# A change to a kernel

A Trainium2 kernel in raw Bass. Each change is traced through the code before it is run; then its result is given, and at the end why.

## The inputs

From the reference program:

~~~python
D_MODEL = 1024
BATCH = 1
SEQ = 512
DEPTH = 1
D_MIX = D_MODEL
D_S5 = D_MIX // 2
S5_GROUP = 16
N_S5_GROUPS = D_S5 // S5_GROUP
S5_STATE = 64
D_GDN = D_MIX - D_S5
GDN_HEAD_DIM = 128
N_GDN_HEADS = D_GDN // GDN_HEAD_DIM
CONV_WIDTH = 4
CHUNK = 64
D_IN = D_S5 + 4 * D_GDN + 2 * N_GDN_HEADS
N_EXPERT_GROUPS = 4
EXPERTS_PER_GROUP = 8
N_EXPERTS = N_EXPERT_GROUPS * EXPERTS_PER_GROUP
TOP_K_IN_GROUP = 2
D_EXPERT = D_MODEL // 4
N_MOD = 6
EPS = 1e-6
DEPTH_2 = 2
N_META = 16
BLOCK = 128
PAD = BLOCK - N_META
D_RNN = D_MODEL
LRU_BLOCKS = 8
LRU_BS = D_RNN // LRU_BLOCKS
LRU_C = 8.0
CONV_A = 4
N_Q_HEADS = 16
N_KV_HEADS = 2
HEAD_DIM = 64
Q_PER_KV = N_Q_HEADS // N_KV_HEADS
WINDOW = 128
Q_DIM = N_Q_HEADS * HEAD_DIM
KV_DIM = N_KV_HEADS * HEAD_DIM
EVEN_IN = 2 * D_RNN + Q_DIM + 2 * KV_DIM
EVEN_MIX = D_RNN + Q_DIM
D_SSM = 2 * D_MODEL
SSD_HEADDIM = 64
SSD_HEADS = D_SSM // SSD_HEADDIM
SSD_GROUPS = 8
SSD_HPG = SSD_HEADS // SSD_GROUPS
SSD_STATE = 128
CONV_C = 4
def setup_inputs(seed=0):
    out = dict(first_inputs(seed))
    for name, value in second_inputs(seed + 1).items():
        if name != "x":
            out[name + "_2"] = value
    return out
def setup_inputs(seed=0):
    import zlib
    import numpy as np
    out = dict(_drawn_inputs(seed))
    spreads = {}
    factors = {'norm1_g': 3.403,
     'lam_re': 64.0,
     'log_step': 101.464,
     's5_b_re': 158.568,
     's5_b_im': 150.832,
     's5_c_re': 167.456,
     's5_c_im': 157.536,
     'w_glu': 2.837,
     'b_glu': 64.0,
     'gdn_norm_g': 3.889,
     'l0_lru_b_a_2': 33.578,
     'l0_lru_b_x_2': 8.0,
     'l0_ffn_conv_b_2': 5.375,
     'l1_ssm_conv_b_2': 7.726,
     'l1_ffn_conv_b_2': 8.0,
     'norm2_g': 6.214,
     'lam_im': 35.304}
    for name, (base, spread) in spreads.items():
        noise = np.random.default_rng([zlib.crc32(name.encode()), seed]).standard_normal(out[name].shape)
        drawn = base * np.exp(spread * noise) if base else spread * noise
        out[name] = jnp.asarray(drawn.astype(out[name].dtype))
    for name, factor in factors.items():
        out[name] = (out[name] * factor).astype(out[name].dtype)
    return out
~~~

## The kernel

This version passes the check below. Parts that the changes do not touch are left out, as marked.

~~~python
from contextlib import ExitStack
import numpy as np
import concourse.bass as bass
from concourse import mybir
F32 = mybir.dt.float32
I32 = mybir.dt.int32
U32 = mybir.dt.uint32
ALU = mybir.AluOpType
ACT = mybir.ActivationFunctionType
AX = mybir.AxisListType.X
P = 128
WORK = 29990
D = 1024
DT = D // P
SEQ = 512
# ... lines 16 to 22 left out
CHUNKS = SEQ // P
LEVELS = 7
# ... lines 25 to 33 stand in the diff
Q_HEADS = 16
HEAD = 64
# ... lines 36 to 41 left out
WSLOTS = 4
UNIT = 16 * P
# ... lines 44 to 66 left out
DOWN_K = FF // 2
# ... lines 68 to 75 left out
PCOL, _n = {}, 0
# ... lines 77 to 82 left out
CCOL, _n = {}, 0
# ... lines 84 to 113 left out
def program(nc, a):
    with ExitStack() as ctx:
# ... lines 116 to 118 left out
        def sem(name):
            if name not in sems:
                sems[name] = ctx.enter_context(nc.semaphore(name))
            return sems[name]
        h = sb("h", DT, T2)
        u = sb("u", DT, T2)
        ring = sb("ring", WSLOTS, UNIT)
# ... lines 126 to 132 left out
        work = sb("work", WORK)
        ps = ctx.enter_context(nc.psum_tensor("ps", [P, 8, 512], F32))
        def at(off, *shape):
            n = int(np.prod(shape))
            v = work[:, off:off + n]
            if len(shape) == 1:
                return v
            names = " ".join(f"d{i}" for i in range(len(shape)))
            return v.rearrange(f"p ({names}) -> p {names}", **{f"d{i}": s for i, s in enumerate(shape)})
        def pcol(name, i=0, n=1):
            return par[:, PCOL[name] + i:PCOL[name] + i + n]
        def ccol(name, i=0, n=1):
            return con[:, CCOL[name] + i:CCOL[name] + i + n]
        ident, ones, upto, eps = ccol("ident", 0, P), ccol("ones", 0, P), ccol("upto", 0, P), ccol("eps")
        def pair(q, half=0, n=512):
# ... lines 148 to 152 left out
        cz = at(0, DT, 63)
# ... lines 154 to 191 left out
        v_new = at(F1 + 16896, HEADS, P)
        dtmp = tmp[:, 0, 0:SEQ].rearrange("p (h n) -> p h n", h=HEADS)
# ... lines 194 to 208 stand in the diff
        r1 = [at(R0 + 976 + 4 * n, CHUNKS) for n in range(12)]
# ... lines 210 to 220 stand in the diff
        k_fm = at(12672, 2, T2)
        v_fm = at(13728, T2)
# ... lines 223 to 237 left out
        T0 = 27392
        xdd = at(T0, 2, 4, HEAD)
# ... lines 240 to 246 stand in the diff
        cdec = [at_u(2048 + 512 * n, 512).rearrange("p (h n) -> p h n", h=4) for n in range(2)]
        xdt = [at_u(3072 + 256 * n, 256).rearrange("p (h n) -> p h n", h=4) for n in range(2)]
# ... lines 249 to 253 left out
        def _(sp):
            def load_unit(n, slot, waits=True):
                if waits:
                    name, count = ENDED[n - WSLOTS]
                    sp.wait_ge(sem(name), count)
                sp.dma_start(ring[:, slot, :], a["stream"][n]).then_inc(sem(f"unit_loaded{slot}"), 16)
# ... lines 260 to 263 left out
            def stream_rest(stage):
                n0, units = U0[stage] + WSLOTS, dict((s[0], s[1]) for s in STAGES)[stage] - WSLOTS
                trips = max(units, 0) // WSLOTS
                if trips > 1 and stage != "in1":
                    per = ENDED[n0][1] - ENDED[n0 - WSLOTS][1]
                    with sp.Fori(0, trips) as i:
                        for j in range(WSLOTS):
                            slot = (n0 + j) % WSLOTS
                            sp.wait_ge(sem("tile_done"), i * per + ENDED[n0 + j - WSLOTS][1])
                            sp.dma_start(ring[:, slot, :], a["stream"][i * WSLOTS + (n0 + j)]
                                         ).then_inc(sem(f"unit_loaded{slot}"), 16)
# ... lines 275 to 278 left out
            sp.dma_start(par[:, :], a["params"]).then_inc(sem("inputs_loaded"), 16)
            sp.dma_start(con[:, :], a["consts"]).then_inc(sem("inputs_loaded"), 16)
            sp.dma_start(h[:, :, META:T2], a["x_fm"]).then_inc(sem("inputs_loaded"), 16)
            sp.dma_start(s5w, a["s5"]).then_inc(sem("inputs_loaded"), 16)
            sp.dma_start(wgate, a["w_gates"].rearrange("p (k n) -> p k n", k=DT)).then_inc(sem("inputs_loaded"), 16)
            sp.dma_start(wrouter[:, :, :], a["w_router"].rearrange("p (k n) -> p k n", k=DT)).then_inc(sem("inputs_loaded"), 16)
            sp.dma_start(h[:, :, 0:META], a["meta_fm"]).then_inc(sem("inputs_loaded"), 16)
            sp.dma_start(wdt[:, :, :], a["w_dt"].rearrange("p (k n) -> p k n", k=DT)).then_inc(sem("inputs_loaded"), 16)
            stream_first("mod1")
            stream_rest("mod1")
# ... lines 289 to 329 stand in the diff
            for stage in ("out0", "up0", "down0", "in2", "out2", "up2", "down2"):
                stream_first(stage)
                stream_rest(stage)
            for k in range(DT):
                sp.wait_ge(sem("h_updated"), 3 * DT + k + 1)
                sp.dma_start(a["out"][:, k, :], h[:, k, META:T2]).then_inc(sem("out_stored"), 16)
            sp.wait_ge(sem("out_stored"), 16 * DT)
        INPUTS = 16 * 8
        @block.tensor
        def _(pe):
# ... lines 340 to 355 left out
            def sums(count, k, first, last, ncols, half_cols, ready=None):
                pe.wait_ge(sem("squares_ready"), count)
# ... lines 358 to 375 left out
            def mod_turned(count, tiles, bank):
                pe.wait_ge(sem("mod_copied"), count)
# ... lines 378 to 396 left out
            m.then_inc(sem("gates_done"), 1)
# ... lines 398 to 439 left out
            pe.matmul(ps[:, 3, 480:496], ones, gate, start=True, stop=True).then_inc(sem("csum_done"), 1)
            pe.wait_ge(sem("qk_ready"), 8)
            pe.wait_ge(sem("silu_qkv"), 12)
            pe.wait_ge(sem("csum_read"), 1)
# ... lines 444 to 529 left out
            pe.wait_ge(sem("mix1_ready"), 8)
# ... lines 531 to 542 left out
            for c in range(CHUNKS):
                for s in range(2):
                    if c >= 1:
                        pe.wait_ge(sem("xtok_read"), 2 * c + s - 1)
                    for k in range(4):
                        m = pe.transpose(ps[:, 2 + s, k * P:(k + 1) * P], u[:, 4 * s + k, c * P:(c + 1) * P], ident)
                    m.then_inc(sem("xtok_done"), 1)
            pe.wait_ge(sem("chosen_ready"), 1)
            for c in range(CHUNKS):
                for j in range(c + 1):
                    pe.matmul(ps[:, 1, 32 * c:32 * c + 32], ones if j < c else ccol("strict", 0, P), r32[5][:, j, :],
                              start=(j == 0), stop=(j == c))
# ... lines 555 to 617 stand in the diff
                    pe.wait_ge(sem("moe_added"), k - 1)
                for c in range(CHUNKS):
                    m = pe.transpose(ps[:, k % 2, c * P:(c + 1) * P], moe[:, c, k * P:(k + 1) * P], ident)
# ... lines 621 to 655 left out
            def scores(n):
# ... lines 657 to 660 left out
                for e in range(2):
                    rows = slice(64 * e, 64 * e + 64)
# ... lines 663 to 716 left out
            def ffn(up, down, n, normed):
# ... lines 718 to 730 left out
                for t in range(DT):
# ... lines 732 to 734 left out
                    for s in range(2):
                        for k in range(FF):
                            slot = (n0 + 2 * t + k // DOWN_K) % WSLOTS
# ... lines 738 to 750 left out
            with pe.Fori(0, 6) as i:
# ... lines 752 to 756 left out
            for c, (lo, cnt) in enumerate(CH2):
# ... lines 758 to 770 stand in the diff
                c, g = SSD[n]
# ... lines 772 to 785 left out
            def ssd_out(n):
# ... lines 787 to 794 left out
                for e in range(4):
                    out = ps[64 * (e % 2):64 * (e % 2) + 64, 4 + n % 2, P * (e // 2):P * (e // 2) + cnt]
                    pe.matmul(out, xdt[n % 2][0:cnt, e, :], decay2[n % 2][0:cnt, e, 0:cnt], start=True, stop=(c == 0),
                              tile_position=(0, 64 * (e % 2)))
                    if c:
                        pe.matmul(out, st2[:, 4 * g + e, :], cdec[n % 2][:, e, 0:cnt], start=False, stop=True,
                                  tile_position=(0, 64 * (e % 2)))
# ... lines 802 to 824 left out
        def _(act):
# ... lines 826 to 832 left out
            def norm_root(n, ncols, banks=None):
# ... lines 834 to 836 left out
                if ncols > 512:
                    act.activation(halves(rs[:, 0:ncols]), ps[:, 6:8, 0:HALF], ACT.Sqrt, bias=eps, scale=1.0 / D
                                   ).then_inc(sem("root_ready"), 1)
                else:
# ... lines 841 to 847 stand in the diff
            act.activation(s5s[:, 0, :], pcol("log_step", 0, 16), ACT.Exp).then_inc(sem("s5_step"), 1)
            act.wait_ge(sem("s5_angle"), 1)
            act.activation(s5s[:, 6, :], s5s[:, 5, :], ACT.Exp)
# ... lines 851 to 865 left out
            for j in range(16):
# ... lines 867 to 874 left out
                else:
                    act.activation(z1[:, j - 12, :], pair(q), ACT.Silu).then_inc(sem("tile_read"), 1)
                if 1 <= j < 13:
                    act.wait_ge(sem("conv_done"), j)
                    act.activation(qkv[:, j - 1, :], qkv[:, j - 1, :], ACT.Silu).then_inc(sem("silu_qkv"), 1)
# ... lines 880 to 892 left out
            act.activation(sp2, sp2, ACT.Exp).then_inc(sem("softplus_exp"), 1)
            act.wait_ge(sem("softplus_one"), 1)
            act.activation(sp3, sp3, ACT.Ln)
            act.activation(sp4[:, 0:HEADS], pcol("a_log", 0, HEADS), ACT.Exp).then_inc(sem("softplus_ln"), 1)
# ... lines 897 to 899 left out
            for t in range(NS5):
                act.wait_ge(sem("tile_done"), Q0["glu"] + t + 1)
                if t:
                    act.wait_ge(sem("mix1_ready"), t)
# ... lines 904 to 908 left out
            act.activation(etail, etail, ACT.Exp).then_inc(sem("gate_exps"), 1)
            for c in range(CHUNKS):
                act.wait_ge(sem("diff_ready"), c + 1)
                act.activation(dtmp, dtmp, ACT.Exp).then_inc(sem("decay_ready"), 1)
# ... lines 913 to 927 left out
            def out_root(c):
                act.wait_ge(sem("squares_used"), 16 + c + 1)
                if c:
                    act.wait_ge(sem("mix1_ready"), NS5 + c)
# ... lines 932 to 944 left out
            for c in range(CHUNKS):
                for s in range(2):
# ... lines 947 to 991 stand in the diff
            act.activation(lam8[:, 2, :], lam8[:, 2, :], ACT.Ln).then_inc(sem("softplus_ln"), 1)
# ... lines 993 to 1105 left out
            def ssm_silu(t):
# ... lines 1107 to 1109 left out
                act.activation(x, x, ACT.Silu).then_inc(sem("ssm_silu"), 1)
# ... lines 1111 to 1119 left out
            act.activation(sb2, sb2, ACT.Exp).then_inc(sem("softplus_exp"), 1)
            act.wait_ge(sem("softplus_one"), 3)
            act.activation(sc2, sc2, ACT.Ln)
            act.activation(egt2[:, 0, :], pcol("a_log2", 0, SSD_H), ACT.Exp).then_inc(sem("softplus_ln"), 1)
            act.wait_ge(sem("tail_arg"), 1)
            act.activation(tail2, tail2, ACT.Exp)
            act.activation(egt2, gt2_, ACT.Exp).then_inc(sem("tail_ready"), 1)
            SSD = [(c, g) for c in range(len(CH2)) for g in range(SSD_G)]
            for n, (c, g) in enumerate(SSD):
# ... lines 1129 to 1133 left out
                act.activation(eg2[n % 2][:, :, 0:cnt], bank[:, :, 0:cnt], ACT.Exp).then_inc(sem("ssd_eg"), 1)
                act.wait_ge(sem("ssd_diff"), n + 1)
                d = decay2[n % 2][0:cnt, :, 0:cnt]
                act.activation(d, d, ACT.Exp).then_inc(sem("ssd_decay"), 1)
# ... lines 1138 to 1156 left out
        def _(dve):
            def ts(out, x, s1, s2, op0, op1=None):
                return dve.tensor_scalar(out, x, s1, s2, op0, op1) if op1 is not None else dve.tensor_scalar(out, x, s1, None, op0)
            def tt(out, x, y, op):
                return dve.tensor_tensor(out, x, y, op)
            def stt(out, x, s, y, op0, op1):
                return dve.scalar_tensor_tensor(out=out, in0=x, scalar=s, in1=y, op0=op0, op1=op1)
            mul, add, sub, lo_, hi_ = ALU.mult, ALU.add, ALU.subtract, ALU.min, ALU.max
            def norm_apply(n, gain, src, dst, ncols, shift=None):
# ... lines 1166 to 1168 left out
                if shift is None:
                    for k in range(DT):
                        stt(dst(k), src(k), gain(k), rs[:, 0:ncols], mul, mul).then_inc(sem("normed"), 1)
                else:
                    stt(dst(0), src(0), gain(0), rs[:, 0:ncols], mul, mul)
                    for k in range(DT):
# ... lines 1175 to 1177 left out
                        ts(dst(k), dst(k), shift(k), None, add).then_inc(sem("normed"), 1)
                dve.drain().then_inc(sem("norm_applied"), 1)
            def conv(out, buf, taps, w, bias, ncols):
# ... lines 1181 to 1183 left out
                else:
                    ts(out, buf[:, n:n + ncols], w(n), bias, mul, add)
                for t in range(n - 1, -1, -1):
                    dve.drain()
                    m = stt(out, buf[:, t:t + ncols], w(t), out, mul, add)
                return m
            def log1p_args(x, m, e):
                ts(m, x, 0.0, None, hi_)
# ... lines 1192 to 1199 stand in the diff
            dve.wait_ge(sem("inputs_loaded"), INPUTS)
            S = lambda n: s5s[:, n, :]
# ... lines 1202 to 1219 left out
            ts(S(4), S(4), -1.0, float(np.float32(np.pi / 2)), mul, add).then_inc(sem("s5_angle"), 1)
# ... lines 1221 to 1341 left out
            dve.wait_ge(sem("gates_done"), 1)
# ... lines 1343 to 1363 left out
                tt(mix[:, t, :], y5[:, t, :], sig, mul).then_inc(sem("mix1_ready"), 1)
            dve.wait_ge(sem("csum_done"), 1)
            dve.wait_ge(sem("beta_ready"), 1)
            dve.tensor_copy(csum, ps[:, 3, 448:464])
            dve.tensor_copy(gtot, ps[:, 3, 480:496]).then_inc(sem("csum_read"), 1)
# ... lines 1369 to 1374 left out
            for c in range(CHUNKS):
# ... lines 1376 to 1382 left out
                ts(dtmp, dtmp, 0.0, None, lo_).then_inc(sem("diff_ready"), 1)
# ... lines 1384 to 1405 left out
            for v in range(LEVELS):
                for c in range(CHUNKS):
# ... lines 1408 to 1410 left out
                    tt(y_inv[:, c], y_inv[:, c], heads(b + 1), sub).then_inc(sem("inverse_ready"), 1)
                dve.drain()
            dve.memset(state[0], 0.0).then_inc(sem("state_ready"), 1)
            dve.wait_ge(sem("rows_zeroed"), 16)
            def out_normed(c):
# ... lines 1416 to 1422 left out
                tt(mix[:, NS5:, tok], mix[:, NS5:, tok], z1[:, :, tok], mul).then_inc(sem("mix1_ready"), 1)
            for c in range(CHUNKS):
# ... lines 1425 to 1427 left out
                tt(v_new, val[:, c], heads(4), sub).then_inc(sem("v_new_ready"), 1)
# ... lines 1429 to 1448 left out
            lg, le = logit[:, :, 0:GROUPS], logit[:, :, GROUPS:]
            over = lambda x, n: x.unsqueeze(2).broadcast_to([P, CHUNKS, n])
            const = lambda name, n: ccol(name, 0, n).unsqueeze(1).broadcast_to([P, CHUNKS, n])
            def first_max(x, n, rank, m, one, t, r):
                dve.tensor_reduce(m, x, AX, hi_)
                dve.drain()
                tt(t, x, over(m, n), ALU.is_equal)
# ... lines 1456 to 1458 left out
                dve.tensor_reduce(r, t, AX, hi_)
# ... lines 1460 to 1466 stand in the diff
            eight = lambda x: x.unsqueeze(3).broadcast_to([P, CHUNKS, GROUPS, 8])
            by_group = lambda x: x.rearrange("p c (g e) -> p c g e", g=GROUPS)
            tt(by_group(r32[0]), by_group(le), eight(r4[0]), mul)
            dve.drain()
            tt(by_group(r32[0]), by_group(r32[0]), eight(r4[2]), add)
            dve.drain()
            first_max(r32[0], EXPERTS, "exp_rank", r1[2], r32[1], r32[4], r1[1])
            dve.drain()
# ... lines 1475 to 1486 stand in the diff
            dve.drain()
            dve.reciprocal(r1[7], r1[4])
            dve.drain()
            tt(r1[8], r1[7], r1[6], mul)
            dve.wait_ge(sem("places_done"), 1)
# ... lines 1492 to 1514 stand in the diff
            dve.drain()
            dve.tensor_reduce(slots[:, 0:CHUNKS], r32[0], AX, add)
# ... lines 1517 to 1562 stand in the diff
            log1p_args(L(3), L(0), L(1)).then_inc(sem("softplus_arg"), 1)
            dve.wait_ge(sem("softplus_exp"), 2)
            ts(L(2), L(1), 1.0, None, add)
            dve.drain()
            stt(L(3), L(2), -1.0, L(1), add, sub)
# ... lines 1568 to 1578 left out
            for c in range(CHUNKS):
# ... lines 1580 to 1582 left out
                stt(moe[:, c, :], y2[:, c, :], r1[8][:, c:c + 1], moe[:, c, :], mul, add).then_inc(sem("moe_ready"), 1)
# ... lines 1584 to 1596 left out
            def lru_tail(i):
# ... lines 1598 to 1602 left out
                stt(t_lru[:, b, :], r_lru[:, b, :], 1.0, t_lru[:, b, :], add, mul).then_inc(sem("lru_square"), 1)
# ... lines 1604 to 1632 left out
            for n in range(len(ATT) + 1):
                if n < len(ATT):
# ... lines 1635 to 1649 left out
                    ts(st(1), st(0), -1.0, None, mul).then_inc(sem("max_ready"), 1)
# ... lines 1651 to 1692 left out
            with dve.Fori(0, SSD_X) as i:
                for j in range(2):
                    dve.wait_ge(sem("tile_read"), i * 2 + (q0 + j + 3))
                    conv_dyn(xbc[:, bass.ds(i * 2 + j, 1), :].rearrange("p o n -> p (o n)"), pad[j], CONV_C,
                             PCOL["ssm_w"] + j, 2 * SSD_X, PCOL["ssm_b"] + j, i * 2).then_inc(sem("ssm_conv"), 1)
# ... lines 1698 to 1704 stand in the diff
            dve.wait_ge(sem("softplus_exp"), 3)
            ts(sc2, sb2, 1.0, None, add)
            dve.drain()
            stt(sa2, sc2, -1.0, sb2, add, sub)
# ... lines 1709 to 1712 left out
            tt(sc2, sc2, sa2, sub)
            dve.drain()
# ... lines 1715 to 1723 stand in the diff
            ts(tail2, tail2, 0.0, None, lo_).then_inc(sem("tail_arg"), 1)
            SSD = [(c, g) for c in range(nc5) for g in range(SSD_G)]
            def ssd_mask(n):
# ... lines 1727 to 1730 left out
                tt(d, d, cbm[0:cnt, b, 0:cnt].unsqueeze(1).broadcast_to([cnt, 4, cnt]), mul).then_inc(sem("ssd_dve"), 1)
# ... lines 1732 to 1774 left out
            for g in range(SSD_G):
# ... lines 1776 to 1778 left out
                for e in range(2):
                    x = xbc[:, 2 * g + e, :]
                    stt(x, x, pcol("gate_norm", 2 * g + e), groot[g % 2], mul, mul).then_inc(sem("mix2_ready"), 1)
# ... lines 1782 to 1784 left out
        def _(pool):
# ... lines 1786 to 1811 left out
            pool.wait_ge(sem("slots_ready"), 1)
            pool.wait_ge(sem("xtok_read"), 8)
            pool.wait_ge(sem("rows_zeroed"), 16)
# ... lines 1815 to 1822 stand in the diff
                                        ).then_inc(sem("rows_gathered"), 16)
# ... lines 1824 to 1849 left out
def _stream(a):
    pairs = [t for i in range(FF) for t in (i, FF + i)]
    w0 = a["l0_w_in_2"]
# ... lines 1853 to 1855 left out
    w0 = np.concatenate([w0[:, :kv], *kdup, w0[:, kv + P:kv + 2 * P]], 1)
# ... lines 1857 to 1872 left out
def _params(a):
    pairs = np.array([t for i in range(FF) for t in (i, FF + i)])
    rows = lambda v: np.broadcast_to(np.asarray(v).reshape(1, -1), (P, np.asarray(v).size))
# ... lines 1876 to 1896 left out
def _s5(a):
    b, c = np.zeros((2, P, 4, P), np.float32), np.zeros((2, P, S5_TILES, 32), np.float32)
    for n, (wb, wc) in enumerate((("s5_b_re", "s5_c_re"), ("s5_b_im", "s5_c_im"))):
        wb, wc = a[wb][0], a[wc][0]
        for g in range(32):
            j, r = g // 2, g % 2
            row = 32 * (j % 4) + 16 * r
# ... lines 1904 to 1939 left out
~~~

## The check

Each version is built for the chip and then run in the instruction-level simulator with its race detector on. The run must end, and the outputs must be finite and agree with the reference within bounds. A version can fail by a data race, a semaphore race, a deadlock, NaN or inf, wrong values, a read of memory that it has not written, or a refusal by the build. The simulator fills memory that was never written with NaN and refuses most reads of bytes that still belong to an earlier tile.

## Change 1, to the kernel above

~~~diff
--- before.py
+++ after.py
@@ -25,9 +25,20 @@
 EXPERTS = 32
 GROUPS = 4
 D_EXPERT = 256
-FREE = 1
-BLOCKS = (2 * SEQ + EXPERTS * (P - 1)) // P
-PAIRS = BLOCKS // 2
+MROWS = 64
+MSLOTS = 5
+OVER = 16
+MSTEPS = [kind for _ in range(8) for kind in (0, 0, 1)]
+MBASE, MEXPERTS = [], []
+for _s, _over in enumerate(MSTEPS):
+    _n = MSTEPS[:_s].count(_over)
+    MBASE.append(EXPERTS * MROWS + P * _n if _over else P * _n)
+    MEXPERTS.append((2 * _n, 2 * _n + 1))
+MROWS_ALL = EXPERTS * MROWS + OVER * MROWS
+def moe_slot(n):
+    return n % MSLOTS
+def moe_loads(n):
+    return sum(1 for m in range(n + 1) if m % MSLOTS == n % MSLOTS and not MSTEPS[m // 2])
 CONV_C = 4
 CONV_F = 3
 LRU = 8
@@ -194,15 +205,18 @@
         egb = tmp[:, 1, 0:SEQ].rearrange("p (h n) -> p h n", h=HEADS)
         wrouter = sb("wrouter", DT, GROUPS + EXPERTS)
         zeros = at(F1 + 16896, 512)
-        xtok = at(0, CHUNKS, D)
-        mw = [at(4096 + 3 * UNIT * p, 3 * UNIT) for p in range(2)]
-        xb = [at(16384 + D * p, D) for p in range(2)]
-        xbt = [at(18432 + D * p, DT, P) for p in range(2)]
-        yb = [at(20480 + D * p, D) for p in range(2)]
-        silu_b = at(22528, 2, D_EXPERT)
-        h_b = at(23040, 2, D_EXPERT)
-        ht_b = at(23552, 2, P)
-        R0 = 23808
+        xtok = ring[:, 0:2, :].rearrange("p s n -> p (s n)").rearrange("p (c n) -> p c n", c=CHUNKS)
+        mw = [at(4096 + 3 * UNIT * n, 3 * UNIT) for n in range(4)]
+        mw.append(ring[:, 0:3, :].rearrange("p s n -> p (s n)"))
+        uf = u[:, :, :].rearrange("p k n -> p (k n)")
+        xb = [uf[:, D * p:D * (p + 1)] for p in range(2)]
+        xbt = [uf[:, D * (2 + p):D * (3 + p)].rearrange("p (k n) -> p k n", k=DT) for p in range(2)]
+        yb = [at(D * p, D) for p in range(2)]
+        silu_b = at(2048, 2, D_EXPERT)
+        h_b = at(2560, 2, D_EXPERT)
+        ht_b = at(3072, 2, P)
+        ocmp = at(3328, OVER, EXPERTS)
+        R0 = 28672
         logit = at(R0, CHUNKS, GROUPS + EXPERTS)
         r32 = [at(R0 + 144 + 128 * n, CHUNKS, EXPERTS) for n in range(6)]
         r4 = [at(R0 + 912 + 16 * n, CHUNKS, GROUPS) for n in range(4)]
@@ -210,11 +224,11 @@
         e32 = [at(R0 + 1024 + 32 * n, EXPERTS) for n in range(6)]
         slots = at(R0 + 1216, 2 * CHUNKS)
         slot_id = at(R0 + 1224, 2 * CHUNKS).bitcast(U32)
-        eid = at(R0 + 1232, P).bitcast(I32)
-        ecol = at(R0 + 1360, 2)
+        orank = at(R0 + 1232, OVER)
+        over_id = at(R0 + 1248, OVER).bitcast(U32)
         y1, y2, moe = at(4096, CHUNKS, D), at(8192, CHUNKS, D), at(12288, CHUNKS, D)
-        rows_in = nc.dram_tensor("rows_in", (BLOCKS * P, D), F32).ap()
-        rows_out = nc.dram_tensor("rows_out", (BLOCKS * P, D), F32).ap()
+        rows_in = nc.dram_tensor("rows_in", (MROWS_ALL, D), F32).ap()
+        rows_out = nc.dram_tensor("rows_out", (MROWS_ALL, D), F32).ap()
         wdt = sb("wdt", DT, SSD_H)
         mix0 = at(0, 2 * LRU, T2)
         q_fm = at(8448, Q_TILES, T2)
@@ -240,7 +254,6 @@
         b_tok = at(T0 + 512, 2, P)
         cbm = at(T0 + 768, 2, P)
         dt2, da2, cs2, gt2_, tail2, egt2, sa2, sb2, sc2 = [at(T0 + 1024 + 160 * n, len(CH2), SSD_H) for n in range(9)]
-        uf = u[:, :, :].rearrange("p k n -> p (k n)")
         at_u = lambda off, n: uf[:, off:off + n]
         decay2 = [at_u(512 * n, 512).rearrange("p (h n) -> p h n", h=4) for n in range(2)]
         eg2 = [at_u(1024 + 512 * n, 512).rearrange("p (h n) -> p h n", h=4) for n in range(2)]
@@ -289,41 +302,35 @@
             for stage in ("in1", "glu"):
                 stream_first(stage)
                 stream_rest(stage)
-            sp.wait_ge(sem("zeros_ready"), 1)
+            sp.wait_ge(sem("zeroed"), 2)
             sp.dma_start(rows_in.rearrange("(p r) n -> p (r n)", p=P).rearrange("p (m n) -> p m n", n=512),
-                         zeros.unsqueeze(1).broadcast_to([P, 2 * BLOCKS, 512])).then_inc(sem("rows_zeroed"), 16)
+                         zeros.unsqueeze(1).broadcast_to([P, MROWS_ALL * D // P // 512, 512])).then_inc(sem("rows_zeroed"), 16)
             stream_first("out1")
+            def load_expert(n):
+                s, kind = n // 2, MSTEPS[n // 2]
+                rows = a["experts"][MEXPERTS[s][n % 2] * P:(MEXPERTS[s][n % 2] + 1) * P, :]
+                slot = moe_slot(n)
+                if n >= MSLOTS:
+                    sp.wait_ge(sem("gu_done"), (n - MSLOTS) // 2 + 1)
+                sp.dma_start(mw[slot][:, 0:2 * UNIT], rows[:, 0:2 * UNIT]).then_inc(sem(f"gu_loaded{slot}"), 16)
+                if n >= MSLOTS:
+                    sp.wait_ge(sem("dn_done"), (n - MSLOTS) // 2 + 1)
+                sp.dma_start(mw[slot][:, 2 * UNIT:], rows[:, 2 * UNIT:]).then_inc(sem(f"dn_loaded{slot}"), 16)
+            def load_rows(s):
+                if s >= 2:
+                    sp.wait_ge(sem("xt_done"), s - 1)
+                sp.dma_start(xb[s % 2], rows_in[MBASE[s]:MBASE[s] + P, :]).then_inc(sem(f"rows_loaded{s % 2}"), 16)
+            sp.wait_ge(sem("mix1_ready"), 8)
+            for n in range(4):
+                load_expert(n)
+            sp.wait_ge(sem("rows_scattered"), 16 * 8)
+            for s in range(len(MSTEPS)):
+                load_rows(s)
+                if s >= 2 and not MSTEPS[s]:
+                    load_expert(2 * s)
+                    load_expert(2 * s + 1)
+            sp.wait_ge(sem("dn_done"), len(MSTEPS) - 1)
             stream_first("in0")
-            sp.wait_ge(sem("expert_ids"), 1)
-            def load_rows(b, p):
-                sp.dma_start(xb[p], rows_in[bass.ds(b * P, P), :]).then_inc(sem(f"rows_loaded{p}"), 16)
-            def expert_rows(b):
-                expert = sp.value_load(eid[0:1, bass.ds(b, 1)], min_val=0, max_val=EXPERTS - 1)
-                return a["experts"][bass.ds(expert * P, P), :]
-            def load_gate_up(rows, p):
-                sp.dma_start(mw[p][:, 0:2 * UNIT], rows[:, 0:2 * UNIT]).then_inc(sem(f"gu_loaded{p}"), 16)
-            def load_down(rows, p):
-                sp.dma_start(mw[p][:, 2 * UNIT:], rows[:, 2 * UNIT:]).then_inc(sem(f"dn_loaded{p}"), 16)
-            first, second = expert_rows(0), expert_rows(1)
-            load_gate_up(first, 0)
-            sp.wait_ge(sem("rows_scattered"), 16 * 8)
-            load_rows(0, 0)
-            load_rows(1, 1)
-            load_down(first, 0)
-            load_gate_up(second, 1)
-            load_down(second, 1)
-            def load_block(b, p):
-                sp.wait_ge(sem("xt_done"), b - 1)
-                load_rows(b, p)
-                rows = expert_rows(b)
-                sp.wait_ge(sem("gu_done"), b - 1)
-                load_gate_up(rows, p)
-                sp.wait_ge(sem("dn_done"), FREE + b - 1)
-                load_down(rows, p)
-            with sp.Fori(1, PAIRS) as i:
-                for p in range(2):
-                    load_block(i * 2 + p, p)
-            load_block(BLOCKS - 1, 0)
             sp.wait_ge(sem("moe_added"), DT)
             sp.dma_start(w_lru, a["w_lru"].rearrange("p (m k n) -> p m k n", m=2, k=LRU)).then_inc(sem("lru_loaded"), 16)
             stream_rest("in0")
@@ -555,63 +562,62 @@
             for j in range(CHUNKS):
                 m = pe.matmul(ps[:, 1, 128:160], ones, r32[5][:, j, :], start=(j == 0), stop=(j == CHUNKS - 1))
             m.then_inc(sem("places_done"), 1)
-            pe.wait_ge(sem("ecol_ready"), 1)
-            pe.matmul(ps[0:1, 5, 0:P], ecol[:, 0:1], ident, start=True, stop=True).then_inc(sem("erow_done"), 1)
-            pe.wait_ge(sem("erow_read"), 1)
-            def rows_turned(b, p, wload):
-                pe.wait_ge(sem(f"rows_loaded{p}"), wload)
-                if b is not None:
-                    pe.wait_ge(sem("xt_read"), b)
+            def rows_turned(s):
+                p = s % 2
+                pe.wait_ge(sem(f"rows_loaded{p}"), 16 * (s // 2 + 1))
+                if s:
+                    pe.wait_ge(sem("xt_read"), s)
                 for k in range(DT):
                     m = pe.transpose(ps[:, 2 + k // 4, k % 4 * P:(k % 4 + 1) * P], xb[p][:, k * P:(k + 1) * P], ident)
                 m.then_inc(sem("xt_done"), 1)
-            def gate_up(b, p, wload, waits=True):
-                pe.wait_ge(sem("xt_read"), b + 1)
-                pe.wait_ge(sem(f"gu_loaded{p}"), wload)
-                if waits:
-                    pe.wait_ge(sem("hidden_ready"), FREE + b - 1)
+            def gate_up(s):
+                p = s % 2
+                pe.wait_ge(sem("xt_read"), s + 1)
+                for n in (2 * s, 2 * s + 1):
+                    if MSTEPS[s]:
+                        pe.wait_ge(sem(f"over_loaded{n % 2}"), 16 * (MSTEPS[:s].count(1) + 1))
+                    else:
+                        pe.wait_ge(sem(f"gu_loaded{moe_slot(n)}"), 16 * moe_loads(n))
+                if s >= 2:
+                    pe.wait_ge(sem("hidden_ready"), s - 1)
                 for k in range(DT):
-                    m = pe.matmul(ps[:, p, :], xbt[p][:, k, :], mw[p][:, k * 512:(k + 1) * 512],
-                                  start=(k == 0), stop=(k == DT - 1))
+                    for e in range(2):
+                        m = pe.matmul(ps[64 * e:64 * e + 64, p, :], xbt[p][:, k, 64 * e:64 * e + 64],
+                                      mw[moe_slot(2 * s + e)][:, k * 512:(k + 1) * 512],
+                                      start=(k == 0), stop=(k == DT - 1), tile_position=(0, 64 * e))
                 m.then_inc(sem("gu_done"), 1)
-            def hidden_turned(b, p):
-                pe.wait_ge(sem("hidden_ready"), FREE + b + 1)
-                pe.wait_ge(sem("ht_read"), FREE + b)
+            def hidden_turned(s):
+                pe.wait_ge(sem("hidden_ready"), s + 1)
+                if s:
+                    pe.wait_ge(sem("ht_read"), s)
                 for k in range(2):
-                    m = pe.transpose(ps[:, 4, k * P:(k + 1) * P], h_b[:, p, k * P:(k + 1) * P], ident)
+                    m = pe.transpose(ps[:, 4, k * P:(k + 1) * P], h_b[:, s % 2, k * P:(k + 1) * P], ident)
                 m.then_inc(sem("ht_done"), 1)
-            def down(b, p, wload):
-                pe.wait_ge(sem("ht_read"), FREE + b + 1)
-                pe.wait_ge(sem(f"dn_loaded{p}"), wload)
-                pe.wait_ge(sem("dn_read"), FREE + b)
-                for s in range(2):
+            def down(s):
+                pe.wait_ge(sem("ht_read"), s + 1)
+                if not MSTEPS[s]:
+                    for n in (2 * s, 2 * s + 1):
+                        pe.wait_ge(sem(f"dn_loaded{moe_slot(n)}"), 16 * moe_loads(n))
+                if s:
+                    pe.wait_ge(sem("dn_read"), s)
+                for half in range(2):
                     for k in range(2):
-                        m = pe.matmul(ps[:, 5 + s, :], ht_b[:, k, :],
-                                      mw[p][:, 2 * UNIT + k * D + 512 * s:2 * UNIT + k * D + 512 * (s + 1)],
-                                      start=(k == 0), stop=(k == 1))
+                        for e in range(2):
+                            w0 = 2 * UNIT + k * D + 512 * half
+                            m = pe.matmul(ps[64 * e:64 * e + 64, 5 + half, :], ht_b[:, k, 64 * e:64 * e + 64],
+                                          mw[moe_slot(2 * s + e)][:, w0:w0 + 512],
+                                          start=(k == 0), stop=(k == 1), tile_position=(0, 64 * e))
                 m.then_inc(sem("dn_done"), 1)
-            pe.drain().then_inc(sem("ht_done"), FREE)
-            pe.drain().then_inc(sem("dn_done"), FREE)
-            rows_turned(None, 0, 16)
-            gate_up(0, 0, 16, False)
-            rows_turned(1, 1, 16)
-            with pe.Fori(0, PAIRS - 1) as i:
-                for p in range(2):
-                    b = i * 2 + p
-                    gate_up(b + 1, 1 - p, i * 16 + 16 * (1 + p), True)
-                    hidden_turned(b, p)
-                    rows_turned(b + 2, p, i * 16 + 32)
-                    down(b, p, i * 16 + 16)
-            n = BLOCKS - 3
-            gate_up(n + 1, 1, 16 * PAIRS)
-            hidden_turned(n, 0)
-            rows_turned(n + 2, 0, 16 * PAIRS + 16)
-            down(n, 0, 16 * PAIRS)
-            gate_up(n + 2, 0, 16 * PAIRS + 16)
-            hidden_turned(n + 1, 1)
-            down(n + 1, 1, 16 * PAIRS)
-            hidden_turned(n + 2, 0)
-            down(n + 2, 0, 16 * PAIRS + 16)
+            rows_turned(0)
+            gate_up(0)
+            rows_turned(1)
+            for s in range(len(MSTEPS)):
+                if s + 1 < len(MSTEPS):
+                    gate_up(s + 1)
+                hidden_turned(s)
+                if s + 2 < len(MSTEPS):
+                    rows_turned(s + 2)
+                down(s)
             pe.wait_ge(sem("moe_ready"), CHUNKS)
             for k in range(DT):
                 if k >= 2:
@@ -758,13 +764,13 @@
                 for k in range(DT):
                     m = pe.matmul(ps[:, 4, SSD_H * c:SSD_H * (c + 1)], u[:, k, lo:lo + P], wdt[:, k, :],
                                   start=(k == 0), stop=(k == DT - 1))
-            m.then_inc(sem("dt_done"), 1)
+            m.then_inc(sem("gates_done"), 1)
             pe.wait_ge(sem("da_ready"), 1)
             for c, (lo, cnt) in enumerate(CH2):
                 pe.matmul(ps[:, 5, SSD_H * c:SSD_H * (c + 1)], upto, da2[:, c, :], start=True, stop=True)
                 m = pe.matmul(ps[:, 6, SSD_H * c:SSD_H * (c + 1)], ones[0:cnt, :], da2[0:cnt, c, :], start=True, stop=True)
-            m.then_inc(sem("cs2_done"), 1)
-            pe.wait_ge(sem("cs2_read"), 1)
+            m.then_inc(sem("csum_done"), 1)
+            pe.wait_ge(sem("csum_read"), 2)
             pe.wait_ge(sem("ssm_silu"), 2 * SSD_X)
             SSD = [(c, g) for c in range(len(CH2)) for g in range(SSD_G)]
             def ssd_in(n):
@@ -841,7 +847,7 @@
                     act.activation(rs[:, 0:ncols], ps[:, 6, 0:ncols], ACT.Sqrt, bias=eps, scale=1.0 / D
                                    ).then_inc(sem("root_ready"), 1)
             act.wait_ge(sem("inputs_loaded"), INPUTS)
-            act.wait_ge(sem("cz_zeroed"), 1)
+            act.wait_ge(sem("zeroed"), 1)
             act.activation(cz[:, :, 31], pcol("c", 0, DT), ACT.Silu).then_inc(sem("cz_ready"), 1)
             norm_squares(0, lambda k: h[:, k, META:T2], lambda k: ("inputs_loaded", INPUTS), 0, SEQ)
             norm_root(0, SEQ)
@@ -947,45 +953,33 @@
                     act.wait_ge(sem("xtok_done"), 2 * c + s + 1)
                     act.activation(xtok[:, c, 512 * s:512 * (s + 1)], ps[:, 2 + s, :], ACT.Copy
                                    ).then_inc(sem("xtok_read"), 1)
-            act.wait_ge(sem("grp_arg"), 1)
-            act.activation(r4[1], r4[1], ACT.Exp).then_inc(sem("grp_exp"), 1)
-            act.wait_ge(sem("top_arg"), 1)
-            act.activation(r1[6], r1[6], ACT.Exp).then_inc(sem("top_exp"), 1)
-            def rows_out_of_psum(b, p, count, waits=True):
-                act.wait_ge(sem("xt_done"), count)
-                if waits:
-                    act.wait_ge(sem("gu_done"), b - 1)
-                act.wait_ge(sem("top_exp"), 1)
-                act.activation(xbt[p].rearrange("p k n -> p (k n)").rearrange("p (s n) -> p s n", s=2), ps[:, 2:4, :],
+            act.wait_ge(sem("choice_arg"), 1)
+            act.activation(r4[1], r4[1], ACT.Exp).then_inc(sem("choice_exp"), 1)
+            act.wait_ge(sem("choice_arg"), 2)
+            act.activation(r1[6], r1[6], ACT.Exp).then_inc(sem("choice_exp"), 1)
+            def rows_out_of_psum(s):
+                act.wait_ge(sem("xt_done"), s + 1)
+                if s >= 2:
+                    act.wait_ge(sem("gu_done"), s - 1)
+                act.activation(xbt[s % 2].rearrange("p k n -> p (k n)").rearrange("p (s n) -> p s n", s=2), ps[:, 2:4, :],
                                ACT.Copy).then_inc(sem("xt_read"), 1)
-            def gate_silu(b, p):
-                act.wait_ge(sem("gu_done"), b + 1)
-                if not isinstance(b, int) or b >= 2:
-                    act.wait_ge(sem("hidden_ready"), FREE + b - 1)
-                act.wait_ge(sem("top_exp"), 1)
-                act.activation(silu_b[:, p, :], ps[:, p, 0:D_EXPERT], ACT.Silu).then_inc(sem("silu_ready"), 1)
-            def store_block(b, p):
-                act.wait_ge(sem("dn_read"), FREE + b + 1)
-                act.dma_start(rows_out[bass.ds(b * P, P), :], yb[p]).then_inc(sem(f"rows_stored{p}"), 16)
-            rows_out_of_psum(0, 0, 1, False)
-            gate_silu(0, 0)
-            rows_out_of_psum(1, 1, 2, False)
-            with act.Fori(0, PAIRS - 1) as i:
-                for p in range(2):
-                    b = i * 2 + p
-                    act.wait_ge(sem("hidden_ready"), FREE + b)
-                    act.wait_ge(sem("gu_done"), b + 2)
-                    act.wait_ge(sem("top_exp"), 1)
-                    act.activation(silu_b[:, 1 - p, :], ps[:, 1 - p, 0:D_EXPERT], ACT.Silu).then_inc(sem("silu_ready"), 1)
-                    rows_out_of_psum(b + 2, p, b + 3)
-                    store_block(b, p)
-            n = BLOCKS - 3
-            gate_silu(n + 1, 1)
-            rows_out_of_psum(n + 2, 0, n + 3)
-            store_block(n, 0)
-            gate_silu(n + 2, 0)
-            store_block(n + 1, 1)
-            store_block(n + 2, 0)
+            def gate_silu(s):
+                act.wait_ge(sem("gu_done"), s + 1)
+                if s >= 2:
+                    act.wait_ge(sem("hidden_ready"), s - 1)
+                act.activation(silu_b[:, s % 2, :], ps[:, s % 2, 0:D_EXPERT], ACT.Silu).then_inc(sem("silu_ready"), 1)
+            def store_block(s):
+                act.wait_ge(sem("dn_read"), s + 1)
+                act.dma_start(rows_out[MBASE[s]:MBASE[s] + P, :], yb[s % 2]).then_inc(sem(f"rows_stored{s % 2}"), 16)
+            rows_out_of_psum(0)
+            gate_silu(0)
+            rows_out_of_psum(1)
+            for s in range(len(MSTEPS)):
+                if s + 1 < len(MSTEPS):
+                    gate_silu(s + 1)
+                if s + 2 < len(MSTEPS):
+                    rows_out_of_psum(s + 2)
+                store_block(s)
             act.wait_ge(sem("softplus_arg"), 2)
             act.activation(lam8[:, 1, :], lam8[:, 1, :], ACT.Exp).then_inc(sem("softplus_exp"), 1)
             act.wait_ge(sem("softplus_one"), 2)
@@ -1192,8 +1186,8 @@
                 ts(e, x, -1.0, None, mul)
                 dve.drain()
                 return tt(e, e, x, lo_)
-            dve.memset(cz, 0.0).then_inc(sem("cz_zeroed"), 1)
-            dve.memset(zeros, 0.0).then_inc(sem("zeros_ready"), 1)
+            dve.memset(cz, 0.0).then_inc(sem("zeroed"), 1)
+            dve.memset(zeros, 0.0).then_inc(sem("zeroed"), 1)
             dve.memset(tmp[:, 0, 0:3], 0.0).then_inc(sem("tile_read"), 1)
             dve.memset(tmp[:, 1, 0:3], 0.0).then_inc(sem("tile_read"), 1)
             dve.drain().then_inc(sem("pads_ready"), 1)
@@ -1460,7 +1454,7 @@
                 dve.drain()
                 tt(one, t, over(r, n), ALU.is_equal)
             first_max(lg, GROUPS, "grp_rank", r1[0], r4[0], r4[2], r1[1])
-            tt(r4[1], lg, over(r1[0], GROUPS), sub).then_inc(sem("grp_arg"), 1)
+            tt(r4[1], lg, over(r1[0], GROUPS), sub).then_inc(sem("choice_arg"), 1)
             dve.drain()
             ts(r4[2], r4[0], -1.0, FAR, add, mul)
             dve.drain()
@@ -1475,12 +1469,12 @@
             stt(r32[2], r32[1], -2.0 * FAR, r32[0], mul, add)
             dve.drain()
             first_max(r32[2], EXPERTS, "exp_rank", r1[3], r32[3], r32[4], r1[1])
-            tt(r1[6], r1[3], r1[2], sub).then_inc(sem("top_arg"), 1)
+            tt(r1[6], r1[3], r1[2], sub).then_inc(sem("choice_arg"), 1)
             dve.drain()
             tt(r32[5], r32[1], r32[3], add).then_inc(sem("chosen_ready"), 1)
-            dve.wait_ge(sem("grp_exp"), 1)
+            dve.wait_ge(sem("choice_exp"), 1)
             dve.tensor_reduce(r1[4], r4[1], AX, add)
-            dve.wait_ge(sem("top_exp"), 1)
+            dve.wait_ge(sem("choice_exp"), 2)
             ts(r1[5], r1[6], 1.0, None, add)
             dve.drain()
             tt(r1[4], r1[4], r1[5], mul)
@@ -1492,23 +1486,32 @@
             dve.tensor_copy(e32[0], ps[:, 1, 128:160])
             dve.memset(e32[4], 1.0)
             dve.drain()
-            ts(e32[1], e32[0], 0.0, None, ALU.is_gt)
-            for v in (1, 2, 3):
-                dve.drain()
-                stt(e32[1], e32[0], 128.0 * v, e32[1], ALU.is_gt, add)
+            ts(e32[1], e32[0], float(MROWS), None, ALU.is_gt)
+            for v in range(2, SEQ // MROWS):
+                dve.drain()
+                stt(e32[1], e32[0], float(MROWS * v), e32[1], ALU.is_gt, add)
             dve.drain()
             dve.tensor_tensor_scan(e32[2], e32[4], e32[1], 0.0, mul, add)
             dve.drain()
-            tt(e32[2], e32[2], e32[1], sub)
-            dve.drain()
-            ts(e32[3], e32[2], ccol("row"), None, ALU.is_le)
-            ts(e32[5], e32[2], float(P), None, mul)
-            dve.drain()
-            dve.tensor_reduce(ecol[:, 1:2], e32[3], AX, add)
-            dve.drain()
-            ts(ecol[:, 0:1], ecol[:, 1:2], -1.0, None, add).then_inc(sem("ecol_ready"), 1)
-            tt(r32[4], ps[:, 1, 0:128].rearrange("p (c n) -> p c n", c=CHUNKS),
+            tt(e32[3], e32[2], e32[1], sub)
+            ts(e32[5], ccol("exp_rank", 0, EXPERTS), -float(MROWS), float(MROWS * EXPERTS), mul, add)
+            tt(ocmp, e32[2].unsqueeze(1).broadcast_to([P, OVER, EXPERTS]),
+               ccol("exp_rank", 0, OVER).unsqueeze(2).broadcast_to([P, OVER, EXPERTS]), add)
+            dve.drain()
+            tt(r32[2], ps[:, 1, 0:128].rearrange("p (c n) -> p c n", c=CHUNKS),
                e32[5].unsqueeze(1).broadcast_to([P, CHUNKS, EXPERTS]), add)
+            ts(r32[0], ps[:, 1, 0:128].rearrange("p (c n) -> p c n", c=CHUNKS), float(MROWS), None, ALU.is_ge)
+            dve.drain()
+            stt(e32[0], e32[3], float(MROWS), e32[5], mul, sub)
+            ts(ocmp, ocmp, float(EXPERTS), None, ALU.is_le)
+            dve.drain()
+            ts(e32[0], e32[0], float(MROWS * (EXPERTS - 1)), None, add)
+            dve.tensor_reduce(orank, ocmp, AX, add)
+            dve.drain()
+            tt(r32[0], r32[0], e32[0].unsqueeze(1).broadcast_to([P, CHUNKS, EXPERTS]), mul)
+            ts(orank, orank, float(P), ccol("row"), mul, add)
+            dve.drain()
+            tt(r32[4], r32[2], r32[0], add)
             dve.drain()
             tt(r32[0], r32[4], r32[1], mul)
             tt(r32[2], r32[4], r32[3], mul)
@@ -1517,46 +1520,28 @@
             dve.tensor_reduce(slots[:, CHUNKS:], r32[2], AX, add)
             dve.drain()
             dve.tensor_copy(slot_id, slots).then_inc(sem("slots_ready"), 1)
-            dve.wait_ge(sem("erow_done"), 1)
-            dve.tensor_copy(eid[0:1, :], ps[0:1, 5, 0:P]).then_inc(sem("expert_ids"), 1)
-            dve.drain().then_inc(sem("erow_read"), 1)
-            def hidden(b, p, count):
-                dve.wait_ge(sem("silu_ready"), count)
-                if not isinstance(b, int) or b >= 2:
-                    dve.wait_ge(sem("ht_done"), FREE + b - 1)
-                tt(h_b[:, p, :], silu_b[:, p, :], ps[:, p, D_EXPERT:], mul).then_inc(sem("hidden_ready"), 1)
-            def hidden_out_of_psum(b):
-                dve.wait_ge(sem("ht_done"), FREE + b + 1)
-                dve.wait_ge(sem("dn_done"), FREE + b)
+            dve.tensor_copy(over_id, orank).then_inc(sem("slots_ready"), 1)
+            def hidden(s):
+                dve.wait_ge(sem("silu_ready"), s + 1)
+                if s >= 2:
+                    dve.wait_ge(sem("ht_done"), s - 1)
+                tt(h_b[:, s % 2, :], silu_b[:, s % 2, :], ps[:, s % 2, D_EXPERT:], mul).then_inc(sem("hidden_ready"), 1)
+            def hidden_out_of_psum(s):
+                dve.wait_ge(sem("ht_done"), s + 1)
+                if s:
+                    dve.wait_ge(sem("dn_done"), s)
                 dve.tensor_copy(ht_b, ps[:, 4, 0:2 * P].rearrange("p (k n) -> p k n", k=2)).then_inc(sem("ht_read"), 1)
-            def rows_ready(b, p, stored):
-                dve.wait_ge(sem("dn_done"), FREE + b + 1)
-                dve.wait_ge(sem(f"rows_stored{p}"), stored)
-                dve.tensor_copy(yb[p].rearrange("p (s n) -> p s n", s=2), ps[:, 5:7, :]).then_inc(sem("dn_read"), 1)
-            dve.drain().then_inc(sem("rows_stored0"), 16 * FREE)
-            dve.drain().then_inc(sem("rows_stored1"), 16 * FREE)
-            dve.drain().then_inc(sem("hidden_ready"), FREE)
-            dve.drain().then_inc(sem("ht_read"), FREE)
-            dve.drain().then_inc(sem("dn_read"), FREE)
-            hidden(0, 0, 1)
-            with dve.Fori(0, PAIRS - 1) as i:
-                for p in range(2):
-                    b = i * 2 + p
-                    hidden_out_of_psum(b)
-                    dve.wait_ge(sem("silu_ready"), b + 2)
-                    dve.wait_ge(sem("ht_done"), FREE + b)
-                    tt(h_b[:, 1 - p, :], silu_b[:, 1 - p, :], ps[:, 1 - p, D_EXPERT:], mul
-                       ).then_inc(sem("hidden_ready"), 1)
-                    rows_ready(b, p, i * 16 + 16 * FREE)
-            n = BLOCKS - 3
-            hidden_out_of_psum(n)
-            hidden(n + 1, 1, n + 2)
-            rows_ready(n, 0, 16 * (PAIRS - 1) + 16 * FREE)
-            hidden_out_of_psum(n + 1)
-            hidden(n + 2, 0, n + 3)
-            rows_ready(n + 1, 1, 16 * (PAIRS - 1) + 16 * FREE)
-            hidden_out_of_psum(n + 2)
-            rows_ready(n + 2, 0, 16 * PAIRS + 16 * FREE)
+            def rows_ready(s):
+                dve.wait_ge(sem("dn_done"), s + 1)
+                if s >= 2:
+                    dve.wait_ge(sem(f"rows_stored{s % 2}"), 16 * (s // 2))
+                dve.tensor_copy(yb[s % 2].rearrange("p (s n) -> p s n", s=2), ps[:, 5:7, :]).then_inc(sem("dn_read"), 1)
+            hidden(0)
+            for s in range(len(MSTEPS)):
+                hidden_out_of_psum(s)
+                if s + 1 < len(MSTEPS):
+                    hidden(s + 1)
+                rows_ready(s)
             L = lambda n: lam8[:, n, :]
             ts(L(3), pcol("lam", 0, LRU), -1.0, None, mul)
             dve.drain()
@@ -1698,7 +1683,7 @@
             nc5 = len(CH2)
             chunks = lambda x: x.unsqueeze(1).broadcast_to([P, nc5, SSD_H])
             psd = lambda b: ps[:, b, 0:nc5 * SSD_H].rearrange("p (c n) -> p c n", c=nc5)
-            dve.wait_ge(sem("dt_done"), 1)
+            dve.wait_ge(sem("gates_done"), 2)
             tt(sa2, psd(4), chunks(pcol("dt_bias2", 0, SSD_H)), add)
             dve.drain()
             log1p_args(sa2, dt2, sb2).then_inc(sem("softplus_arg"), 1)
@@ -1715,9 +1700,9 @@
             tt(dt2, dt2, sc2, add)
             dve.drain()
             stt(da2, dt2, -1.0, chunks(egt2[:, 0, :]), mul, mul).then_inc(sem("da_ready"), 1)
-            dve.wait_ge(sem("cs2_done"), 1)
+            dve.wait_ge(sem("csum_done"), 2)
             dve.tensor_copy(cs2, psd(5))
-            dve.tensor_copy(gt2_, psd(6)).then_inc(sem("cs2_read"), 1)
+            dve.tensor_copy(gt2_, psd(6)).then_inc(sem("csum_read"), 1)
             dve.drain()
             tt(tail2, gt2_, cs2, sub)
             dve.drain()
@@ -1815,8 +1800,20 @@
             for n in range(2 * CHUNKS):
                 pool.indirect_dma_start(out=rows_in, out_offset=bass.IndirectOffsetOnAxis(ap=slot_id[:, n:n + 1], axis=0),
                                         in_=xtok[:, n % CHUNKS, :], in_offset=None).then_inc(sem("rows_scattered"), 16)
-            pool.wait_ge(sem("rows_stored0"), 16 * FREE + 16 * PAIRS + 16)
-            pool.wait_ge(sem("rows_stored1"), 16 * FREE + 16 * PAIRS)
+            pool.wait_ge(sem("slots_ready"), 2)
+            pool.wait_ge(sem("rows_scattered"), 16 * 8)
+            for n in range(2 * len(MSTEPS)):
+                if MSTEPS[n // 2]:
+                    if n >= MSLOTS:
+                        pool.wait_ge(sem("gu_done"), (n - MSLOTS) // 2 + 1)
+                        pool.wait_ge(sem("dn_done"), (n - MSLOTS) // 2 + 1)
+                    o = MEXPERTS[n // 2][n % 2]
+                    pool.indirect_dma_start(out=mw[moe_slot(n)], out_offset=None, in_=a["experts"],
+                                            in_offset=bass.IndirectOffsetOnAxis(ap=over_id[:, o:o + 1], axis=0),
+                                            bounds_check=EXPERTS * P - 1, oob_is_err=False
+                                            ).then_inc(sem(f"over_loaded{n % 2}"), 16)
+            pool.wait_ge(sem("rows_stored0"), 16 * (len(MSTEPS) // 2))
+            pool.wait_ge(sem("rows_stored1"), 16 * (len(MSTEPS) // 2))
             for n in range(2 * CHUNKS):
                 pool.indirect_dma_start(out=(y1 if n < CHUNKS else y2)[:, n % CHUNKS, :], out_offset=None, in_=rows_out,
                                         in_offset=bass.IndirectOffsetOnAxis(ap=slot_id[:, n:n + 1], axis=0)
~~~

### Trace

1. Hunks in order.
   - Constants: MROWS 64, MSLOTS 5, 24 steps in `MSTEPS`, `MBASE`, `MEXPERTS`.
   - Layout: xtok and `mw[4]` go into `ring`; xb and xbt into `u`; `mw[0..3]` at work 4096..28672; yb, silu_b, h_b, ht_b, ocmp at 0..3840; R0 at 28672; orank and over_id replace eid and ecol; the DRAM row tensors change size.
   - SP: zeroing count, expert and row loads, `stream_first("in0")` later.
   - PE: per-expert 64-row matmuls in banks 0, 1, 5, 6.
   - Renamed semaphores: zeroed, choice_arg, choice_exp, gates_done, csum_done, csum_read.
   - ACT and DVE loops unrolled; DVE slot arithmetic new; Pool gathers overflow experts.

2. Sizes. Each trio has two ordinary steps and one overflow step, so 16 ordinary steps cover 32 experts and 8 overflow steps cover 16 tiles. `MROWS_ALL` = 2048 + 1024 = 3072. MBASE runs 0, 128, 2048, 256, 384, 2176; the last overflow base is 2944, ending at 3072. The zero broadcast count is 3072*1024/128/512 = 48, matching 24 rows of 1024 per partition. R0 ends at 28672 + 1264 = 29936, below WORK 29990. `mw[3]` ends at 4096 + 4*6144 = 28672, exactly R0. `mw[4]` is 3 ring slots, 6144 columns. xb and xbt use 4096 columns of `u`, which has DT*T2 = 4224 if T2 is 528.

3. Can 16 overflow tiles be too few? An expert with c rows needs ceil(c/64)-1 extra tiles, at most (c-1)/64. With 1024 assignments the sum is below 16, so at most 15. The comparisons with 64..448 cover counts up to 512. It suffices.

4. Slot arithmetic. With exp_rank = 32-e (its table is left out; `first_max` picking the first maximum needs a descending positive rank), e32[5] = 2048-64*rank = 64e. The overflow row is place + 64e + (64*excl - 64e + 1984) = 2048 + 64*excl + (place-64). Correct. orank counts experts with cum + 32 - o <= 32, that is cum <= o, which gives the expert holding tile o. Times 128 plus `row` it is a row of `a["experts"]`. An unused tile gives 32*128+p, past `bounds_check` 4095, and is skipped.

5. DVE hazards there: e32[3], e32[5] and ocmp are written, drained, then read; r32[2] and r32[0] likewise before `tt(r32[4], r32[2], r32[0], add)`; orank is reduced, drained, scaled, then drained several times before `tensor_copy(over_id, orank)`. The skill warns that a same-engine read-after-write is not safe by itself; each dependent pair here has a drain between. r32[1] and r32[3], still needed, are untouched.

6. Could a skipped gather leave unwritten bytes in a slot? Tile n=4 goes to slot 4, the ring, already holding streamed weights and xtok. n=5 goes to slot 0, which held expert 0. Stale finite weights multiply zero rows, so nothing non-finite arises.

7. Slot reuse. n=5: Pool waits gu_done and dn_done 1, step 0. n=6 and 7 (SP, step 3): 1 and 2, steps 0 and 1, which own n=1 and n=2. n=9 into slot 4: (4)//2+1 = 3, step 2, its former owner. n=46, 47: 21 and 22, steps 20 and 21, owners of 41 and 42. Gate-up columns wait gu_done and down columns dn_done; Pool waits both.

8. Load counts. gu_loaded0 rises at n=0 and next at n=15, since 5 and 10 are overflow; moe_loads(15) = 2, wait 32. gu_loaded1: n=1 then n=6, wait 32. over_loaded gets 16 per overflow step and parity; the next issue, n=10, waits for gu_done 3, past step 2's wait on it. No two transfers in flight share one count.

9. Deadlock? SP at s runs load_rows(s) on xt_done s-1, then loads n=2s+1 on dn_done s-1. PE reaches rows_turned(s) in trip s-2 before down(s-2), and its rows load precedes the expert loads on SP. gate_up(s) comes in trip s-1, after down(s-2). s=3: load needs dn_done 2, from trip 1; gate_up(3) is in trip 2. Last s=22: needs dn_done 21, trip 20; gate_up(22) is in trip 21. Pool at n=11 needs 4; gate_up(5) is in trip 4, after down(3). No cycle.

10. ACT's store waits dn_read s+1 after silu s+1 and xt s+2, the order in which PE and DVE supply them. rows_ready(2) waits rows_stored0 16; s=23 waits rows_stored1 176, eleven stores. Pool waits 192 on each, twelve stores. Matches.

11. PSUM. The e=0 and e=1 accumulations interleave in one bank, each with its own start. The skill says the start clears bits only in the written quadrants: 0-63 and 64-127 are disjoint. They are column tiles of one row position, which may share a bank. Bank 0/1 reuse waits hidden_ready s-1, after both readers; banks 2/3 wait xt_read, 4 ht_read, 5/6 dn_read. DVE reads a gate-up bank only after silu_ready.

12. Moved buffers. xtok in ring slots 0 and 1: ACT writes after xtok_done, and PE issues those transposes after `pe.wait_ge(sem("mix1_ready"), 8)` and the out1 code; matmuls complete in order. xb over `u` waits rows_scattered 128, behind xtok_read 8 and so PE's reads of `u`. Pool's ring write waits the same scatters. `stream_first("in0")` waits dn_done 23; the last slot-4 tile is n=44, step 22. Step 23 uses slots 1 and 2, in work. Closed.

13. SP writes `mw[0..3]`, work 4096..28672, from mix1_ready 8 on. Who still reads there? out1 reads `mix`, whose address is left out; eight tiles of 512 are 4096 columns and would fit 0..4096. Zeros are released because DVE waits rows_zeroed before the recurrence. Other late GDN readers are in lines left out; nothing printed shows one after the last out_normed. It stays an open risk, not a finding.

14. Merged semaphores: zeroed 1 then 2 from DVE in order; choice_arg and choice_exp alternate on single engines; gates_done, csum_done and csum_read reach 2 only in the second layer, with earlier waits at 1. Both slots_ready increments come from DVE copies in order. Consistent.

15. Weighing: slots, counts, rows and banks agree on every trip tried. The riskiest new access is SP's early load over 4096..28672, held by `sp.wait_ge(sem("mix1_ready"), 8)`; with the addresses hidden, a race is the main alternative. The forecast is a pass.

Verdict before the run: it passes the check (chance of passing: 75 in 100).

### Result

The version passed the check. It also gave the right result on a Trainium2 chip.

## Why change 1 passed

A near version failed with a data race:

~~~text
RaceCondition: Single-core race (core 0)
READ(work) without proper synchronization with prior op WRITE(work) which is DVE instruction #673, but this READ is only synchronized with DVE instructions through #671.
Prior Instruction I-10836 : DVE TensorScalarPtr out=[dt.float32@work_set+29856:[[29990, 128], [1, 32]]] in=[dt.float32@con_set+1844:[[1879, 128], [1, 32]], -64, 2048] op0=AluOpType.mult reverse0=False op1=AluOpType.add reverse1=False apply_transpose=False is_tensor_scalar_addr=False is_scalar_tensor_tensor=False is_tensor_tensor_scan=False negate_second_output=False 
[cut]
~~~

From that version to this one:

~~~diff
--- before.py
+++ after.py
@@ -38,7 +38,5 @@
 def moe_slot(n):
     return n % MSLOTS
-def gu_count(n):
-    return sum(1 for m in range(n + 1) if m % MSLOTS == n % MSLOTS)
-def dn_count(n):
+def moe_loads(n):
     return sum(1 for m in range(n + 1) if m % MSLOTS == n % MSLOTS and not MSTEPS[m // 2])
 CONV_C = 4
@@ -577,5 +575,8 @@
                 pe.wait_ge(sem("xt_read"), s + 1)
                 for n in (2 * s, 2 * s + 1):
-                    pe.wait_ge(sem(f"gu_loaded{moe_slot(n)}"), 16 * gu_count(n))
+                    if MSTEPS[s]:
+                        pe.wait_ge(sem(f"over_loaded{n % 2}"), 16 * (MSTEPS[:s].count(1) + 1))
+                    else:
+                        pe.wait_ge(sem(f"gu_loaded{moe_slot(n)}"), 16 * moe_loads(n))
                 if s >= 2:
                     pe.wait_ge(sem("hidden_ready"), s - 1)
@@ -597,5 +598,5 @@
                 if not MSTEPS[s]:
                     for n in (2 * s, 2 * s + 1):
-                        pe.wait_ge(sem(f"dn_loaded{moe_slot(n)}"), 16 * dn_count(n))
+                        pe.wait_ge(sem(f"dn_loaded{moe_slot(n)}"), 16 * moe_loads(n))
                 if s:
                     pe.wait_ge(sem("dn_read"), s)
@@ -1497,4 +1498,5 @@
             tt(ocmp, e32[2].unsqueeze(1).broadcast_to([P, OVER, EXPERTS]),
                ccol("exp_rank", 0, OVER).unsqueeze(2).broadcast_to([P, OVER, EXPERTS]), add)
+            dve.drain()
             tt(r32[2], ps[:, 1, 0:128].rearrange("p (c n) -> p c n", c=CHUNKS),
                e32[5].unsqueeze(1).broadcast_to([P, CHUNKS, EXPERTS]), add)
@@ -1810,5 +1812,5 @@
                                             in_offset=bass.IndirectOffsetOnAxis(ap=over_id[:, o:o + 1], axis=0),
                                             bounds_check=EXPERTS * P - 1, oob_is_err=False
-                                            ).then_inc(sem(f"gu_loaded{moe_slot(n)}"), 16)
+                                            ).then_inc(sem(f"over_loaded{n % 2}"), 16)
             pool.wait_ge(sem("rows_stored0"), 16 * (len(MSTEPS) // 2))
             pool.wait_ge(sem("rows_stored1"), 16 * (len(MSTEPS) // 2))
~~~

The easiest place to break was the new slot arithmetic on DVE. `ts(e32[5], ccol("exp_rank", 0, EXPERTS), -float(MROWS), ...)` writes 32 columns at work 28672 + 1024 + 160 = 29856, and `tt(r32[2], ..., e32[5]...)` reads them two instructions later, with the `ocmp` write between. In the passing version a `dve.drain()` stands before that read.

The near version lacked it, and its run failed with a data race. The message's prior instruction writes work 29856 from con with -64 and 2048, which is that `ts`; its reader is "only synchronized with DVE instructions through #671" while the write is #673. The message is cut before naming the reader; likely it is `tt(r32[2], ...)`, the first read of `e32[5]` without a drain after the write.

The rule comes from the message and from the Trainium skill on VectorE: program order on one engine does not make a read after a write safe. The skill also measured one intervening DVE op as removing the staleness, and the near version had one, so the checker is stricter here than those measurements; no chip run of that version is shown.

Elsewhere the slot waits `(n - MSLOTS) // 2 + 1` match the former owners, as in n=46 (21) and n=47 (22).

The trace in hindsight. Step 5 decided it: it names `e32[5]` as "written, drained, then read", the pair whose drain the near version lacked. The recounts agree: 3072 rows, R0 ending at 29936, moe_loads(15) = 2, twelve stores per parity. Step 12 leans on left-out out1 code, step 13 on the hidden address of `mix` and unseen late readers, and step 4 assumes the `exp_rank` table from how `first_max` works. The pass settles step 13's doubt about loads over 4096..28672 for the checker; the chip run gave the right result as well.

To carry over. When vector arithmetic is rewritten into a chain of small DVE instructions, pair each read of a just-written column with a drain or wait after its write; an unrelated instruction between them does not satisfy this checker.
